# A change to a kernel

A Trainium2 kernel in raw Bass. Each change is traced through the code before it is run; then its result is given, and at the end why.

## The inputs

From the reference program:

~~~python
D_MODEL = 1024
BATCH = 1
SEQ = 256
DEPTH = 2
CHUNK = 64
N_A_LAYERS = DEPTH // 2
N_B_LAYERS = DEPTH - N_A_LAYERS
MIX_WIDTH = D_MODEL
MEM_TOKENS = 256
MEM_HEADS = 4
MEM_WIDTH = D_MODEL // 4
MEM_HEAD_DIM = MEM_WIDTH // MEM_HEADS
A_WIDTH = MIX_WIDTH - MEM_WIDTH
A_HEADS = 4
A_HEAD_DIM = A_WIDTH // A_HEADS
A_CONV = 4
B_HEAD_DIM = 64
B_HEADS = A_WIDTH // B_HEAD_DIM
B_WIDTH = B_HEADS * B_HEAD_DIM
BAND_CHUNKS = 9
BAND = BAND_CHUNKS * CHUNK
KV_PAD = BAND - CHUNK
MAX_REL = 128
REL_SIZE = MAX_REL + CHUNK
D_FF = ((8 * D_MODEL // 3 + 127) // 128) * 128
FFN_CONV = 3
A_IN = 4 * A_WIDTH + 2 * A_HEADS + MEM_WIDTH
B_IN = B_WIDTH + MEM_WIDTH
EPS = 1e-6
D_FF_2 = 2816
N_NORMS = 6
HEAD_DIM = 64
CONV_CH = 512
CONV_K = 31
SWA_HQ = 8
SWA_HKV = 2
SWA_G = SWA_HQ // SWA_HKV
WINDOW = 128
BLK = 128
FOX_H = 16
AB_IN = 2 * CONV_CH + SWA_HQ * HEAD_DIM + 2 * SWA_HKV * HEAD_DIM
AB_OUT = CONV_CH + SWA_HQ * HEAD_DIM
FOX_IN = 3 * FOX_H * HEAD_DIM + FOX_H
NEG = -1e30
def setup_inputs(seed=0):
    out = dict(first_inputs(seed))
    for name, value in second_inputs(seed + 1).items():
        if name != "x":
            out[name + "_2"] = value
    return out
def setup_inputs(seed=0):
    import zlib
    import numpy as np
    out = dict(_drawn_inputs(seed))
    spreads = {}
    factors = {'a_conv_b': 5.126, 'ffn_conv_b': 3.146, 'conv_ln_b_2': 3.628}
    for name, (base, spread) in spreads.items():
        noise = np.random.default_rng([zlib.crc32(name.encode()), seed]).standard_normal(out[name].shape)
        drawn = base * np.exp(spread * noise) if base else spread * noise
        out[name] = __import__('jax').numpy.asarray(drawn.astype(out[name].dtype))
    for name, factor in factors.items():
        out[name] = (out[name] * factor).astype(out[name].dtype)
    return out
~~~

## The kernel

This version passes the check below. Parts that the changes do not touch are left out, as marked.

~~~python
from contextlib import ExitStack
import concourse.bass as bass
from concourse import mybir
F32 = mybir.dt.float32
F32R = mybir.dt.float32r
BF16 = mybir.dt.bfloat16
ALU = mybir.AluOpType
ACT = mybir.ActivationFunctionType
AXX = mybir.AxisListType.X
P = 128
D = 1024
NCH = D // P
SEQ = 256
NTB = SEQ // P
HALF = 512
RING = 10
SLOTE = 1056
EPS = 1e-6
DFF = 2816
FW = 256
STEPS = DFF // FW
LAST = STEPS - 1
FCH = DFF // P
# ... lines 24 to 28 left out
DH = 64
# ... lines 30 to 41 left out
CAUSAL = 3 * P
GATES = 2 * A_HEADS
NARROW = 264
GROUPS = {"M0": (0, 4, 512), "M1": (4, 4, 512), "GQ": (8, 2, NARROW), "VO0": (10, 4, 512), "VO1": (14, 4, 512),
          "QK0": (18, 4, 512), "QK1": (22, 4, 512), "QK2": (26, 4, 512), "VO2": (30, 4, 512),
          "KV0": (108, 4, 512), "KV1": (112, 4, 512), "KV2": (116, 4, 512), "BIN0": (120, 4, 512), "BIN1": (124, 4, 512),
          "ABG": (268, 4, 512), "ABU": (272, 4, 512), "ABQ": (276, 4, 512), "ABK": (280, 2, 256),
          "FVB": (422, 2, NARROW), "FVA": (424, 2, NARROW), "FV0": (426, 4, 512),
          "FP0": (430, 4, 512), "FP1": (434, 4, 512), "FP2": (438, 4, 512), "FP3": (442, 4, 512)}
# ... lines 51 to 64 stand in the diff
OUT = {"a": (34, [6, 7, 0, 1, 2, 3, 4, 5], 2), "band": (128, [0, 1, 2, 3, 4, 5, 6, 7], 4),
       "swa": (282, [4, 5, 6, 7, 0, 1, 2, 3], 4), "fox": (446, [0, 1, 2, 3, 4, 5, 6, 7], 4)}
EVENTS = ["a", 0, "band", 1, 2, "swa", 3, 4, "fox", 5]
EV = {name: n for n, name in enumerate(EVENTS)}
POST = 4
FINAL = EV[1]
FREED = {}
def count_releases():
    n = 0
    for name in ORDER:
        a, ns, _ = GROUPS[name]
        for t in range(a, a + ns - 1):
# ... lines 77 to 93 stand in the diff
PARAM_TILES = 5
C_MIX, C_FFN, C_KV, C_FINAL, C_ACW, C_ACB, C_AHG = 0, 16, 32, 40, 48, 96, 108
C_NG2, C_LNG, C_LNB = 128, 224, 228
C_FCW = [256, 384]
C_FCB = [256 + 66, 384 + 66]
C_CW, C_CB = 512, 636
NORMS = {"a": (1, 1, 0, C_MIX), 0: (2, 2, 1, C_FFN), "kv": (3, 3, 2, C_KV), "band": (3, 4, 2, C_MIX + 8),
# ... lines 101 to 122 left out
def build(nc, x, mem, norm_mix_g, norm_ffn_g, a_w_in, a_gate_b, a_conv_w, a_conv_b, a_head_g, a_w_out,
# ... lines 124 to 128 left out
    with ctx:
        def sb(name, shape, dt=F32):
            return ctx.enter_context(nc.sbuf_tensor(name, shape, dt))
        def sem(name):
            return ctx.enter_context(nc.semaphore(name))
        w_hi = sb("w_hi", [P, RING, SLOTE], F32R)
        with nc.sbuf_tensor("raw", [P, RING, SLOTE], F32) as raw:
            pass
        w_lo = sb("w_lo", [P, RING, SLOTE], F32R)
        x_tok = sb("x_tok", [P, NTB, D])
# ... lines 139 to 146 stand in the diff
        qk = sb("qk", [P, 16, SEQ])
        vals = sb("vals", [P, NTB * D])
        mk = sb("mk", [P, 2, MCH, SEQ])
        mv = sb("mv", [P, 2, NTB, MCH * P])
        p_sb = sb("p_sb", [P, 2, 2 * 512])
        pt_sb = sb("pt_sb", [P, 2, 2 * 512])
        gpad = sb("gpad", [P, 2, 2 + SEQ])
        junk = sb("junk", [P, D], BF16)
        ident = sb("ident", [P, P])
        mean_c = sb("mean_c", [P, P])
        turn8 = sb("turn8", [P, P])
# ... lines 158 to 164 stand in the diff
        gate_b = sb("gate_b", [P, GATES])
        fox_b = sb("fox_b", [P, FOX_H])
        sink = sb("sink", [P, SWA_HQ])
        sink8 = sb("sink8", [P, SWA_HQ])
# ... lines 169 to 179 left out
        rx = sb("rx", [P, NTB])
        ssh = sb("ssh", [P, NTB, 2])
# ... lines 182 to 184 left out
        with nc.sbuf_tensor("aux", [P, B_HEADS * CAUSAL], F32) as aux:
# ... lines 186 to 206 left out
        hg = qk[:, 0:8, :].rearrange("p (b c) t -> p b (c t)", b=NTB)
        qm = qk[:, 14:16, :]
        sqv = tk[:, :, :].rearrange("p b (c t) -> p (b c) t", c=2)
        rstd_c = qk[:, 5, :]
        def diag(j):
            if j < 16:
                return qk[:, 8 + j // 2, j % 2 * P:(j % 2 + 1) * P]
# ... lines 214 to 220 stand in the diff
        hid_t = [p_sb[:, b, FW:2 * FW] for b in range(NTB)]
        gu_t = [p_sb[:, b, 0:2 * FW] for b in range(NTB)]
        gate_cv = [p_sb[:, b, 512:768].rearrange("p (k t) -> p k t", k=2) for b in range(NTB)]
        gate_f = [p_sb[:, b, 768:1024].rearrange("p (k t) -> p k t", k=2) for b in range(NTB)]
        hid_f = [pt_sb[:, b, 0:FW].rearrange("p (k t) -> p k t", k=2) for b in range(NTB)]
# ... lines 226 to 233 stand in the diff
            if kind == "mem0":
                return mem_out[:, part, c - ACH, :]
            return act_parts[:, part, c, :]
        def slot_size(t):
            return 4 * NARROW if t in NARROW_SLOTS else 2 * HALF
# ... lines 239 to 244 stand in the diff
        place, before = {}, {}
        for phase, ways in WAYS.items():
            for n, way in enumerate(ways):
                earlier = [k for k in range(n) if ways[k] == way]
                place[PAIR0[phase] + n] = two[way]
                before[PAIR0[phase] + n] = PAIR0[phase] + earlier[-1] + 1 if earlier else 0
        landed = [sem(f"landed{r}") for r in range(RING)]
        hi_done = sem("hi_done")
        lo_done = sem("lo_done")
        w_tm = sem("w_tm")
        w_dn = sem("w_dn")
        pj_full = [sem(f"pj_full{b}") for b in range(NTB)]
        pj_free = [sem(f"pj_free{b}") for b in range(NTB)]
        t_full = [sem(f"t_full{b}") for b in range(NTB)]
        t_free = [sem(f"t_free{b}") for b in range(NTB)]
        acc_full = sem("acc_full")
# ... lines 261 to 263 left out
        x_upd = sem("x_upd")
        x_fin = sem("x_fin")
        sq_x = sem("sq_x")
        std_x = sem("std_x")
        rx_done = sem("rx_done")
        sq_h = sem("sq_h")
        sum_h = sem("sum_h")
# ... lines 271 to 276 stand in the diff
        ff_cp = [sem(f"ff_cp{b}") for b in range(NTB)]
        ff_cv = [sem(f"ff_cv{b}") for b in range(NTB)]
        ident_ready = sem("ident_ready")
# ... lines 280 to 347 left out
        def cols(c0, c=0, n=1):
            return par[:, c0 + c:c0 + c + n]
        @block.sync
        def _(sp):
            def slot_free(t):
# ... lines 353 to 359 stand in the diff
                a, ns, n = GROUPS[name]
                k, v = NCH // ns, by_rows(w)
                for i in range(ns):
                    slot_free(a + i)
                    sp.dma_start(raw[:, (a + i) % RING, 0:k * n].rearrange("p (k n) -> p k n", k=k),
                                 v[:, i * k:(i + 1) * k, n0:n0 + n]).then_inc(landed[(a + i) % RING], 16)
            def out_rows(phase, w):
                first, order, _ = OUT[phase]
                for i, c in enumerate(order):
                    slot_free(first + i)
# ... lines 370 to 388 stand in the diff
            for b in range(NTB):
                sp.dma_start(x_tok[:, b, :], x[0, b * P:(b + 1) * P, :]).then_inc(x_in[b], 16)
            group("M1", mem_w_kv[1], 0)
# ... lines 392 to 396 left out
            sp.wait_ge(tabr_ready, 1)
            sp.dma_start(tab_dram, tabr).then_inc(tab_out, 16)
            group("VO2", a_w_in[0], 2 * A_WIDTH + 2 * HALF)
            out_rows("a", a_w_out[0])
            def load_relb():
                sp.wait_ge(acc_full, 4 * EV["a"] + 4)
                sp.wait_ge(tab_out, 16)
# ... lines 404 to 417 left out
            out_rows("swa", ab_w_out_2[0])
            def swap_keys():
                for b in range(NTB):
# ... lines 421 to 427 stand in the diff
            fv = by_rows(fox_w_in_2[0])
            for m in range(4):
                for i in range(4):
                    t = GROUPS[f"FP{m}"][0] + i
                    slot_free(t)
                    dst = raw[:, t % RING, 0:2 * HALF].rearrange("p (k n) -> p k n", k=2)
                    for part in range(2):
                        n0 = part * D + m * SEQ
                        sp.dma_start(dst[:, :, part * SEQ:(part + 1) * SEQ], fv[:, 2 * i:2 * i + 2, n0:n0 + SEQ]).then_inc(landed[t % RING], 16)
            out_rows("fox", fox_w_out_2[0])
            ffn(5, ffn_w_gate_2[1, 1], 0, ffn_w_up_2[1, 1], 0, ffn_w_down_2[1, 1])
            for b in range(NTB):
                for half in range(2):
                    sp.wait_ge(x_upd, 4 * EV[5] + 2 * b + half + 1)
                    sp.dma_start(out[0, b * P:(b + 1) * P, half * HALF:(half + 1) * HALF],
                                 x_tok[:, b, half * HALF:(half + 1) * HALF]).then_inc(stored, 16)
# ... lines 444 to 538 left out
        def _(act):
            split = [0]
            def splits(upto):
                while split[0] <= min(upto, SLOTS - 1):
                    t = split[0]
                    act.wait_ge(landed[t % RING], LANDED[t])
                    n = slot_size(t)
                    nc.scalar.copy(w_hi[:, t % RING, 0:n], raw[:, t % RING, 0:n]).then_inc(hi_done, 1)
                    split[0] += 1
            def fetch_table(function):
                nc.scalar.activation(fetch[:, :], eps[:, 0:1], function)
            def moment_x(ni, b):
# ... lines 551 to 554 left out
                else:
                    act.wait_ge(x_upd, 4 * (ni - 1 if ni <= N_FINAL else ni - 2) + 2 * b + 2)
                nc.scalar.activation(junk[:, :], x_tok[:, b, :], ACT.Square, accum_out=ssx[:, b:b + 1]).then_inc(sq_x, 1)
                act.wait_ge(sq_x, 2 * ni + b + 1)
                nc.scalar.activation(ssx[:, b:b + 1], ssx[:, b:b + 1], ACT.Sqrt, bias=eps[:, 0:1], scale=1.0 / D).then_inc(std_x, 1)
            def moment_h(e, b):
# ... lines 561 to 571 stand in the diff
            def normed_hi(key, b):
                idx, inst, ni, col = NORMS[key]
                for half in range(2):
                    act.wait_ge(xt_full, 4 * idx + 2 * b + half + 1)
                    for c in range(4 * half, 4 * half + 4):
                        nc.scalar.activation(act_part(0, c, b), acc[b][half][:, c % 4 * P:(c % 4 + 1) * P], ACT.Copy,
                                             scale=cols(col, c)).then_inc(ah, 1)
            def arrive(e, key, table):
                first = OUT[EVENTS[e]][0] + NCH if EVENTS[e] in OUT else FFN_AT[EVENTS[e]] + 6 * STEPS
# ... lines 581 to 596 left out
            def rx_ready(key, b):
                act.wait_ge(rx_done, 2 * NORMS[key][2] + b + 1)
            def whole(name, b):
# ... lines 600 to 656 stand in the diff
                return nc.scalar.activation(tk[:, b, 0:n], pj[b][:, at:at + n], ACT.Copy, scale=rx[:, b:b + 1])
            def to_values(b, at, lo, n):
                return nc.scalar.activation(vtok[:, b, at:at + n], pj[b][:, lo:lo + n], ACT.Copy, scale=rx[:, b:b + 1])
            def turned(name, dst, b, n):
                act.wait_ge(t_full[b], TI[name] + 1)
                nc.scalar.copy(dst, tb[b][:, 0:n * P].rearrange("p (k t) -> p k t", k=n)).then_inc(t_free[b], 1)
            def exps(phase, n):
# ... lines 664 to 669 left out
                for half in range(2):
                    src = place[g][:, half * 512:] if kind[:3] in ("mem", "ban") else s_sb[:, g % 2, half * 512:]
                    for b, (lo, hi) in enumerate(cuts(kind)):
                        c = 2 * half + b
                        ins = nc.scalar.activation(p_sb[:, g % 2, half * 512 + lo:half * 512 + hi], src[:, lo:hi], ACT.Exp,
                                                   bias=sm[:, c:c + 1], scale=DH ** -0.5, accum_out=sm[:, 4 + c:5 + c])
# ... lines 676 to 953 left out
        def _(dve):
            chain = [0]
            split = [0]
            def step(ins):
                chain[0] += 1
                ins.then_inc(dve_step, 1)
                dve.wait_ge(dve_step, chain[0])
            def splits(upto):
                while split[0] <= min(upto, SLOTS - 1):
                    t = split[0]
                    dve.wait_ge(hi_done, t + 1)
                    r, n = t % RING, slot_size(t)
                    nc.vector.tensor_tensor(w_lo[:, r, 0:n], raw[:, r, 0:n], w_hi[:, r, 0:n], ALU.subtract).then_inc(lo_done, 1)
                    split[0] += 1
            def root_x(ni, b):
                dve.wait_ge(std_x, 2 * ni + b + 1)
                nc.vector.reciprocal(rx[:, b:b + 1], ssx[:, b:b + 1]).then_inc(rx_done, 1)
            def rx_ready(key, b):
                dve.wait_ge(rx_done, 2 * NORMS[key][2] + b + 1)
            def normed_lo(key, b):
                idx, inst, ni, col = NORMS[key]
                for half in range(2):
                    dve.wait_ge(ah, 16 * inst + 8 * b + 4 * half + 4)
                    for c in range(4 * half, 4 * half + 4):
                        nc.vector.scalar_tensor_tensor(out=act_part(1, c, b), in0=acc[b][half][:, c % 4 * P:(c % 4 + 1) * P],
                                                       scalar=cols(col, c), in1=act_part(0, c, b), op0=ALU.mult,
                                                       op1=ALU.subtract).then_inc(al, 1)
            def rows(half):
                return slice(half * HALF, (half + 1) * HALF)
            def residual(e, b):
                p = e - POST
# ... lines 985 to 997 stand in the diff
                    for half in range(2):
                        nc.vector.scalar_tensor_tensor(out=x_tok[:, b, rows(half)], in0=hg[:, b, rows(half)], scalar=rs[:, b:b + 1],
                                                       in1=x_tok[:, b, rows(half)], op0=ALU.mult, op1=ALU.add).then_inc(x_upd, 1)
            def final_norm(b):
                root_x(N_FINAL, b)
                dve.wait_ge(rx_done, 2 * N_FINAL + b + 1)
                dve.wait_ge(x_upd, 4 * FINAL + 2 * b + 2)
                dve.wait_ge(gain_in, 16)
                for half in range(2):
                    nc.vector.scalar_tensor_tensor(out=x_tok[:, b, rows(half)], in0=x_tok[:, b, rows(half)], scalar=rx[:, b:b + 1],
                                                   in1=post_g[:, rows(half)], op0=ALU.mult, op1=ALU.mult).then_inc(x_fin, 1)
            def arrive(e, key):
                first = OUT[EVENTS[e]][0] + NCH if EVENTS[e] in OUT else FFN_AT[EVENTS[e]] + 6 * STEPS
                ni = NORMS[key][2]
                for b in range(NTB):
# ... lines 1013 to 1018 left out
                    if b == 0:
                        splits(first + 3)
                root_x(ni, 1)
# ... lines 1022 to 1086 stand in the diff
                                             tb[b][:, at * P:(at + n) * P].rearrange("p (k t) -> p k t", k=n))
            def scores(phase, n):
                kind, h, _ = PAIRS[phase][n]
                g = PAIR0[phase] + n
# ... lines 1091 to 1459 left out
        def _(pe):
            def mm(dst, a, w, start, stop):
                return nc.tensor.matmul(dst, a, w, start=start, stop=stop, skip_group_check=True)
            def slot_ready(t):
                pe.wait_ge(lo_done, t + 1)
            def whole_slot(t, k):
                n = slot_size(t) // k
                return [w[:, t % RING, 0:k * n].rearrange("p (k n) -> p k n", k=k) for w in (w_hi, w_lo)]
            def project(name, b):
                a, ns, n = GROUPS[name]
                per = NCH // ns
                if GI[name]:
                    pe.wait_ge(pj_free[b], GI[name])
                for k in range(NCH):
                    t = a + k // per
                    if k % per == 0:
                        slot_ready(t)
                    hi, lo = whole_slot(t, per)
                    mm(pj[b][:, 0:n], act_part(0, k, b), hi[:, k % per, :], k == 0, False)
                    mm(pj[b][:, 0:n], act_part(0, k, b), lo[:, k % per, :], False, False)
                    ins = mm(pj[b][:, 0:n], act_part(1, k, b), hi[:, k % per, :], False, k == NCH - 1)
                    if b and k % per == per - 1 and k < NCH - 1:
                        ins.then_inc(w_tm, 1)
                ins.then_inc(pj_full[b], 1)
            def first_project(name, b, key, mid=None):
                a, ns, n = GROUPS[name]
                per, inst = NCH // ns, NORMS[key][1]
                if GI[name]:
                    pe.wait_ge(pj_free[b], GI[name])
                for k in range(NCH):
                    if k % per == 0:
                        slot_ready(a + k // per)
                    hi, lo = whole_slot(a + k // per, per)
                    pe.wait_ge(ah, 16 * inst + 8 * b + k + 1)
                    mm(pj[b][:, 0:n], act_part(0, k, b), hi[:, k % per, :], k == 0, False)
                    mm(pj[b][:, 0:n], act_part(0, k, b), lo[:, k % per, :], False, False)
                if mid:
                    mid()
                for k in range(NCH):
                    hi, lo = whole_slot(a + k // per, per)
                    pe.wait_ge(al, 16 * inst + 8 * b + k + 1)
                    ins = mm(pj[b][:, 0:n], act_part(1, k, b), hi[:, k % per, :], False, k == NCH - 1)
                    if b and k % per == per - 1 and k < NCH - 1:
                        ins.then_inc(w_tm, 1)
                ins.then_inc(pj_full[b], 1)
            def turn(name, b, n, src=None):
                pe.wait_ge(pj_free[b], GI[name] + 1)
                if TI[name]:
                    pe.wait_ge(t_free[b], TI[name])
                src = tk[:, b, :] if src is None else src
                for c in range(n):
                    ins = nc.tensor.transpose(tb[b][:, c * P:(c + 1) * P], src[:, c * P:(c + 1) * P], ident[:, :])
                ins.then_inc(t_full[b], 1)
            def turn_x(key, b):
                idx = NORMS[key][0]
                for half in range(2):
                    if idx == 1:
                        pe.wait_ge(x_in[b], 16)
                    elif idx - 2 == FINAL:
                        pe.wait_ge(x_fin, 2 * b + half + 1)
                    else:
                        pe.wait_ge(x_upd, 4 * (idx - 2) + 2 * b + half + 1)
                    for c in range(4):
                        ins = nc.tensor.transpose(acc[b][half][:, c * P:(c + 1) * P],
# ... lines 1524 to 1539 stand in the diff
                            end = s == LAST and k == 1
                            mm(acc[b][half], h_hi, hi[:, half, :], s == 0 and k == 0, False)
                            mm(acc[b][half], h_hi, lo[:, half, :], False, False)
                            ins = mm(acc[b][half], h_lo, hi[:, half, :], False, end)
                            if end:
                                ins.then_inc(acc_full, 1)
# ... lines 1546 to 1578 stand in the diff
                    c, t = order[i], first + i
                    slot_ready(t)
                    ready(c, b)
                    hi, lo = whole_slot(t, 2)
# ... lines 1583 to 1585 left out
                    for half in range(2):
# ... lines 1587 to 1589 left out
                        if end:
                            ins.then_inc(acc_full, 1)
                    if b and not end:
                        ins.then_inc(w_dn, 1)
# ... lines 1594 to 1969 left out
~~~

## The check

Each version is built for the chip and then run in the instruction-level simulator with its race detector on. The run must end, and the outputs must be finite and agree with the reference within bounds. A version can fail by a data race, a semaphore race, a deadlock, NaN or inf, wrong values, a read of memory that it has not written, or a refusal by the build. The simulator fills memory that was never written with NaN and refuses most reads of bytes that still belong to an earlier tile.

## Change 1, to the kernel above

~~~diff
--- before.py
+++ after.py
@@ -51,14 +51,17 @@
 FFN_AT = [42, 136, 202, 290, 356, 454]
 SLOTS = 520
 for f in range(6):
-    for s in range(STEPS):
-        GROUPS[(f, s)] = (FFN_AT[f] + 6 * s, 4, 512)
-def steps(f):
-    return [(f, s) for s in range(STEPS)]
+    GROUPS[("ffn", f)] = (FFN_AT[f], 4, 512)
+def gate_slots(f, s):
+    return FFN_AT[f] + 4 + 6 * (s - 1)
+def down_slots(f, s):
+    return gate_slots(f, s + 1) + 4 if s < LAST else FFN_AT[f] + 64
+def later(f, s):
+    return LAST * f + s
 NARROW_SLOTS = {a + i for a, ns, n in GROUPS.values() if n == NARROW for i in range(ns)}
-ORDER = ["M0", "M1", "GQ", "VO0", "VO1", "QK0", "QK1", "QK2", "VO2"] + steps(0) + \
-        ["KV0", "KV1", "KV2", "BIN0", "BIN1"] + steps(1) + steps(2) + ["ABG", "ABU", "ABQ", "ABK"] + steps(3) + steps(4) + \
-        ["FVB", "FVA", "FV0", "FP0", "FP1", "FP2", "FP3"] + steps(5)
+ORDER = ["M0", "M1", "GQ", "VO0", "VO1", "QK0", "QK1", "QK2", "VO2"] + [("ffn", 0)] + \
+        ["KV0", "KV1", "KV2", "BIN0", "BIN1"] + [("ffn", 1)] + [("ffn", 2)] + ["ABG", "ABU", "ABQ", "ABK"] + [("ffn", 3)] + [("ffn", 4)] + \
+        ["FVB", "FVA", "FV0", "FP0", "FP1", "FP2", "FP3"] + [("ffn", 5)]
 GI = {name: n for n, name in enumerate(ORDER)}
 TI = {name: n for n, name in enumerate(g for g in ORDER if g not in
                                        ("VO0", "VO1", "VO2", "KV2", "ABG", "FVB", "FVA", "FV0"))}
@@ -77,17 +80,24 @@
             n += 1
             FREED[t] = ("tm", n)
         FREED[a + ns - 1] = ("pj", GI[name] + 1)
+        if name[0] == "ffn":
+            for s in range(1, STEPS):
+                for part in range(2):
+                    t = gate_slots(name[1], s) + 2 * part
+                    n += 1
+                    FREED[t] = ("tm", n)
+                    FREED[t + 1] = ("gu", 2 * later(name[1], s) - 1 + part)
     n = 0
     for e, name in enumerate(EVENTS):
         slots = [OUT[name][0] + i for i in range(NCH)] if name in OUT else \
-            [FFN_AT[name] + 6 * s + 4 + k for s in range(STEPS) for k in range(2)]
+            [down_slots(name, s) + k for s in range(STEPS) for k in range(2)]
         for t in slots[:-1]:
             n += 1
             FREED[t] = ("dn", n)
         FREED[slots[-1]] = ("acc", 4 * e + 4)
 count_releases()
 def split_in_two(t):
-    return any(a <= t < a + 6 * STEPS and (t - a) % 6 < 4 for a in FFN_AT) or 430 <= t < 446
+    return any(a <= t < a + 4 for a in FFN_AT) or 430 <= t < 446
 LANDED = []
 for t in range(SLOTS):
     LANDED.append((LANDED[t - RING] if t >= RING else 0) + (32 if split_in_two(t) else 16))
@@ -139,8 +149,9 @@
         act_parts = sb("act_parts", [P, 2, NCH, SEQ], F32R)
         with nc.sbuf_tensor("tk", [P, NTB, HALF], F32) as tk:
             pass
-        hid_parts = sb("hid_parts", [P, 2, 2, SEQ], F32R)
-        hid_last = sb("hid_last", [P, 2, 2, P], F32R)
+        hid_even = sb("hid_even", [P, 2, 2, SEQ], F32R)
+        hid_odd = sb("hid_odd", [P, 2, 2, SEQ], F32R)
+        rstd = sb("rstd", [P, SEQ])
         with nc.sbuf_tensor("post_g", [P, D], F32) as post_g:
             pass
         mem_out = sb("mem_out", [P, 2, MCH, SEQ], F32R)
@@ -158,7 +169,6 @@
         tri = sb("tri", [P, 2 * P])
         causal = sb("causal", [P, CAUSAL])
         dist = sb("dist", [P, CAUSAL])
-        diag_end = sb("diag_end", [P, P])
         fetch = sb("fetch", [P, 1])
         eps = sb("eps", [P, 2])
         par = sb("par", [P, PARAM_TILES * P])
@@ -214,7 +224,7 @@
             if j < 30:
                 at = (j - 16) // 7 * D + P + (j - 16) % 7 * P
                 return vals[:, at:at + P]
-            return diag_end[:, :]
+            return turn8[:, :]
         vaug = vals[:, 0:NTB * A_HEADS * VA].rearrange("p (b h e) -> p b h e", b=NTB, h=A_HEADS)
         vtok = vals[:, :].rearrange("p (b f) -> p b f", b=NTB)
         gate_t = [p_sb[:, b, 0:FW] for b in range(NTB)]
@@ -226,8 +236,15 @@
         conv_gate = [p_sb[:, b, 0:HALF] for b in range(NTB)]
         def act_part(part, c, b):
             return act_parts[:, part, c, b * P:(b + 1) * P]
+        gate_all = pt_sb[:, 0, 512:1024].rearrange("p (k t) -> p k t", k=2)
+        gate_cv_all = pt_sb[:, 1, 512:1024].rearrange("p (k t) -> p k t", k=2)
+        gate_act = p_sb[:, 0, 0:512].rearrange("p (k t) -> p k t", k=2)
+        hid_all = p_sb[:, 0, 512:1024].rearrange("p (k t) -> p k t", k=2)
+        rstd2 = rstd[:, :].rearrange("p (a t) -> p a t", a=1).to_broadcast([P, 2, SEQ])
+        def hid_whole(s, part):
+            return (hid_odd if s % 2 else hid_even)[:, part, :, :]
         def hid_part(s, b, part):
-            return hid_last[:, part, :, :] if s == LAST and b == 1 else hid_parts[:, part, :, b * P:(b + 1) * P]
+            return hid_whole(s, part)[:, :, b * P:(b + 1) * P]
         def out_whole(kind, c, part):
             if kind == "fox" and c < 4:
                 return fox_parts[:, part, c, :]
@@ -239,6 +256,8 @@
         two = [ctx.enter_context(nc.psum_tensor(f"two{j}", [P, 1024], F32)) for j in range(4)]
         bank = [two[j // 2][:, j % 2 * 512:(j % 2 + 1) * 512] for j in range(8)]
         acc = [[bank[0], bank[1]], [bank[2], bank[3]]]
+        def gate_up(s, part):
+            return bank[(4 if s % 2 else 6) + part]
         pj, tb, st = bank[4:6], bank[6:8], bank[3]
         def hm_turned(b, c):
             return (pj if b else tb)[c // 4][:, c % 4 * P:(c % 4 + 1) * P]
@@ -271,6 +290,15 @@
         std_h = sem("std_h")
         hg_done = sem("hg_done")
         gain_in = sem("gain_in")
+        gu_full = sem("gu_full")
+        rstd_ps = sem("rstd_ps")
+        ff_raw = sem("ff_raw")
+        ff_tap0 = sem("ff_tap0")
+        ff_conv = sem("ff_conv")
+        ff_act = sem("ff_act")
+        ff_hid = sem("ff_hid")
+        ff_hid_hi = sem("ff_hid_hi")
+        ff_hid_lo = sem("ff_hid_lo")
         ff_ga = [sem(f"ff_ga{b}") for b in range(NTB)]
         ff_hi = [sem(f"ff_hi{b}") for b in range(NTB)]
         ff_lo = [sem(f"ff_lo{b}") for b in range(NTB)]
@@ -353,7 +381,7 @@
                 if t < RING:
                     return
                 kind, n = FREED[t - RING]
-                sp.wait_ge({"tm": w_tm, "pj": pj_full[1], "dn": w_dn, "acc": acc_full}[kind], n)
+                sp.wait_ge({"tm": w_tm, "pj": pj_full[1], "gu": gu_full, "dn": w_dn, "acc": acc_full}[kind], n)
             def by_rows(w):
                 return w.rearrange("(k p) n -> p k n", p=P)
             def group(name, w, n0):
@@ -370,19 +398,28 @@
                     sp.dma_start(raw[:, (first + i) % RING, 0:D], w[c * P:(c + 1) * P, :]).then_inc(landed[(first + i) % RING], 16)
             def ffn(f, w_gate, g0, w_up, u0, w_down, between=None):
                 gv, uv = by_rows(w_gate), by_rows(w_up)
-                for s in range(STEPS):
+                for i in range(4):
+                    t = FFN_AT[f] + i
+                    slot_free(t)
+                    dst = raw[:, t % RING, 0:2 * HALF].rearrange("p (k n) -> p k n", k=2)
+                    sp.dma_start(dst[:, :, 0:FW], gv[:, 2 * i:2 * i + 2, g0:g0 + FW]).then_inc(landed[t % RING], 16)
+                    sp.dma_start(dst[:, :, FW:2 * FW], uv[:, 2 * i:2 * i + 2, u0:u0 + FW]).then_inc(landed[t % RING], 16)
+                for s in range(STEPS + 1):
                     if between and s in between:
                         between[s]()
-                    for i in range(4):
-                        t = FFN_AT[f] + 6 * s + i
-                        slot_free(t)
-                        dst = raw[:, t % RING, 0:2 * HALF].rearrange("p (k n) -> p k n", k=2)
-                        sp.dma_start(dst[:, :, 0:FW], gv[:, 2 * i:2 * i + 2, g0 + s * FW:g0 + (s + 1) * FW]).then_inc(landed[t % RING], 16)
-                        sp.dma_start(dst[:, :, FW:2 * FW], uv[:, 2 * i:2 * i + 2, u0 + s * FW:u0 + (s + 1) * FW]).then_inc(landed[t % RING], 16)
-                    for k in range(2):
-                        t = FFN_AT[f] + 6 * s + 4 + k
-                        slot_free(t)
-                        sp.dma_start(raw[:, t % RING, 0:D], w_down[(2 * s + k) * P:(2 * s + k + 1) * P, :]).then_inc(landed[t % RING], 16)
+                    if 1 <= s < STEPS:
+                        for part, (v, n0) in enumerate(((gv, g0), (uv, u0))):
+                            for i in range(2):
+                                t = gate_slots(f, s) + 2 * part + i
+                                slot_free(t)
+                                sp.dma_start(raw[:, t % RING, 0:2 * HALF].rearrange("p (k n) -> p k n", k=4),
+                                             v[:, 4 * i:4 * i + 4, n0 + s * FW:n0 + (s + 1) * FW]).then_inc(landed[t % RING], 16)
+                    if s:
+                        for k in range(2):
+                            t = down_slots(f, s - 1) + k
+                            slot_free(t)
+                            c = 2 * (s - 1) + k
+                            sp.dma_start(raw[:, t % RING, 0:D], w_down[c * P:(c + 1) * P, :]).then_inc(landed[t % RING], 16)
             for b in range(NTB):
                 sp.dma_start(mem_tok[:, b, :], mem[0, b * P:(b + 1) * P, :]).then_inc(mem_in[b], 16)
             group("M0", mem_w_kv[0], 0)
@@ -421,7 +458,8 @@
                     sp.wait_ge(t_free[b], TI["ABK"] + 1)
                 sp.dma_start(kswap[0:64, :], qk[64:128, 4, :]).then_inc(kswap_in, 16)
                 sp.dma_start(kswap[64:128, :], qk[0:64, 4, :]).then_inc(kswap_in, 16)
-            ffn(3, ffn_w_gate_2[0, 1], 0, ffn_w_up_2[0, 1], 0, ffn_w_down_2[0, 1], {0: swap_keys})
+            swap_keys()
+            ffn(3, ffn_w_gate_2[0, 1], 0, ffn_w_up_2[0, 1], 0, ffn_w_down_2[0, 1])
             ffn(4, ffn_w_gate_2[1, 0], 0, ffn_w_up_2[1, 0], 0, ffn_w_down_2[1, 0])
             for name, n0 in (("FVB", 2824), ("FVA", 2560), ("FV0", 2048)):
                 group(name, fox_w_in_2[0], n0)
@@ -561,11 +599,12 @@
                 p, scale = e - POST, (1.0 if EVENTS[e] in OUT else 4.0) / D
                 bias = eps[:, 0:1] if EVENTS[e] in OUT else eps[:, 1:2]
                 act.wait_ge(acc_full, 4 * e + 2 * b + 1)
-                nc.scalar.activation(junk[:, 0:HALF], acc[b][0], ACT.Square, accum_out=ssh[:, b, 0:1]).then_inc(sq_h, 1)
+                gain = 1.0 if EVENTS[e] in OUT else rx[:, b:b + 1]
+                nc.scalar.activation(junk[:, 0:HALF], acc[b][0], ACT.Square, scale=gain, accum_out=ssh[:, b, 0:1]).then_inc(sq_h, 1)
                 act.wait_ge(sq_h, 4 * p + 2 * b + 1)
                 nc.scalar.activation(msh[:, b:b + 1], ssh[:, b, 0:1], ACT.Identity, bias=bias, scale=scale).then_inc(sum_h, 1)
                 act.wait_ge(acc_full, 4 * e + 2 * b + 2)
-                nc.scalar.activation(junk[:, HALF:D], acc[b][1], ACT.Square, accum_out=ssh[:, b, 1:2]).then_inc(sq_h, 1)
+                nc.scalar.activation(junk[:, HALF:D], acc[b][1], ACT.Square, scale=gain, accum_out=ssh[:, b, 1:2]).then_inc(sq_h, 1)
                 act.wait_ge(sq_h, 4 * p + 2 * b + 2)
                 act.wait_ge(sum_h, 2 * p + b + 1)
                 nc.scalar.activation(msh[:, b:b + 1], ssh[:, b, 1:2], ACT.Sqrt, bias=msh[:, b:b + 1], scale=scale).then_inc(std_h, 1)
@@ -600,57 +639,55 @@
                 act.wait_ge(pj_full[b], GI[name] + 1)
             def ffn(f, conv):
                 first = FFN_AT[f]
-                def silu(s, b):
-                    whole((f, s), b)
-                    if s == 0:
-                        rx_ready(f, b)
+                def silu(b):
+                    whole(("ffn", f), b)
+                    rx_ready(f, b)
                     nc.scalar.activation(gate_t[b], pj[b][:, 0:FW], ACT.Silu, scale=rx[:, b:b + 1]).then_inc(ff_ga[b], 1)
-                def hid_hi(s, b):
-                    act.wait_ge(t_full[b], TI[(f, s)] + 1)
-                    nc.scalar.copy(hid_part(s, b, 0), tb[b][:, 0:2 * P].rearrange("p (k t) -> p k t", k=2)).then_inc(ff_hi[b], 1)
-                def take(s, b):
-                    whole((f, s), b)
-                    if s == 0:
-                        rx_ready(f, b)
-                    nc.scalar.activation(gu_t[b], pj[b], ACT.Copy, scale=rx[:, b:b + 1]).then_inc(pj_free[b], 1)
-                def conv_hid(s, b):
-                    n = STEPS * f + s
-                    act.wait_ge(t_full[b], TI[(f, s)] + 1)
-                    if n:
-                        act.wait_ge(ff_cv[1], n)
+                def hid_hi(b):
+                    act.wait_ge(t_full[b], TI[("ffn", f)] + 1)
+                    nc.scalar.copy(hid_part(0, b, 0), tb[b][:, 0:2 * P].rearrange("p (k t) -> p k t", k=2)).then_inc(ff_hi[b], 1)
+                def take(b):
+                    whole(("ffn", f), b)
+                    rx_ready(f, b)
+                    nc.scalar.activation(gu_t[b][:, 0:FW], pj[b][:, 0:FW], ACT.Copy, scale=rx[:, b:b + 1])
+                    nc.scalar.copy(gu_t[b][:, FW:2 * FW], pj[b][:, FW:2 * FW]).then_inc(pj_free[b], 1)
+                def conv_hid(b):
+                    act.wait_ge(t_full[b], TI[("ffn", f)] + 1)
+                    if f:
+                        act.wait_ge(ff_cv[1], f)
                     nc.scalar.copy(gpad[:, :, 2 + b * P:2 + (b + 1) * P],
                                    tb[b][:, 0:2 * P].rearrange("p (k t) -> p k t", k=2)).then_inc(ff_cp[b], 1)
-                    act.wait_ge(ff_cv[b], n + 1)
+                    act.wait_ge(ff_cv[b], f + 1)
                     nc.scalar.activation(gate_f[b], gate_cv[b], ACT.Silu).then_inc(ff_ga[b], 1)
-                    act.wait_ge(t_free[b], TI[(f, s)] + 1)
-                    nc.scalar.copy(hid_part(s, b, 0), hid_f[b]).then_inc(ff_hi[b], 1)
+                    act.wait_ge(t_free[b], TI[("ffn", f)] + 1)
+                    nc.scalar.copy(hid_part(0, b, 0), hid_f[b]).then_inc(ff_hi[b], 1)
                 go, out_of = (take, conv_hid) if conv else (silu, hid_hi)
-                go(0, 0)
+                go(0)
                 splits(first + 7)
-                go(0, 1)
+                go(1)
                 splits(first + 9)
-                out_of(0, 0)
-                go(1, 0)
-                out_of(0, 1)
-                out_of(1, 0)
-                splits(first + 13)
-                go(1, 1)
-                out_of(1, 1)
-                splits(first + 19)
-                for s in range(2, LAST):
-                    go(s, 0)
-                    splits(first + 6 * s + 7)
-                    out_of(s, 0)
-                    splits(first + 6 * s + 9)
-                    go(s, 1)
-                    splits(first + 6 * s + 11)
-                    out_of(s, 1)
-                    splits(first + 6 * s + 13)
-                go(LAST, 0)
-                splits(first + 6 * LAST + 7)
-                out_of(LAST, 0)
-                go(LAST, 1)
-                out_of(LAST, 1)
+                out_of(0)
+                out_of(1)
+                for s in range(1, STEPS):
+                    n = later(f, s)
+                    act.wait_ge(ff_raw, n)
+                    if conv:
+                        if n > 1:
+                            act.wait_ge(ff_act, n - 1)
+                        for k in range(2):
+                            c = 2 * s + k
+                            ins = nc.scalar.activation(gate_cv_all[:, k, :], gate_all[:, k, :], ACT.Identity,
+                                                       bias=cols(C_FCB[f], c), scale=cols(C_FCW[f] + 2 * FCH, c))
+                        ins.then_inc(ff_tap0, 1)
+                        splits(gate_slots(f, s) + 7)
+                        act.wait_ge(ff_conv, n)
+                    if n > 1:
+                        act.wait_ge(ff_hid, n - 1)
+                    nc.scalar.activation(gate_act, gate_cv_all if conv else gate_all, ACT.Silu).then_inc(ff_act, 1)
+                    splits(gate_slots(f, s) + 9)
+                    act.wait_ge(ff_hid, n)
+                    nc.scalar.copy(hid_whole(s, 0), hid_all).then_inc(ff_hid_hi, 1)
+                    splits(gate_slots(f, s) + 11)
             def to_tk(name, key, b, n=HALF, at=0):
                 whole(name, b)
                 rx_ready(key, b)
@@ -985,13 +1022,17 @@
                 if e < POST:
                     for half in range(2):
                         dve.wait_ge(acc_full, 4 * e + 2 * b + half + 1)
-                        nc.vector.tensor_tensor(x_tok[:, b, rows(half)], acc[b][half], x_tok[:, b, rows(half)], ALU.add).then_inc(x_upd, 1)
+                        nc.vector.scalar_tensor_tensor(out=x_tok[:, b, rows(half)], in0=acc[b][half],
+                                                       scalar=1.0 if EVENTS[e] in OUT else rx[:, b:b + 1],
+                                                       in1=x_tok[:, b, rows(half)], op0=ALU.mult, op1=ALU.add).then_inc(x_upd, 1)
                 else:
                     if b == 0:
                         dve.wait_ge(gain_in, 16 * (p + 2))
                     for half in range(2):
                         dve.wait_ge(sq_h, 4 * p + 2 * b + half + 1)
-                        nc.vector.tensor_tensor(hg[:, b, rows(half)], acc[b][half], post_g[:, rows(half)], ALU.mult).then_inc(hg_done, 1)
+                        nc.vector.scalar_tensor_tensor(out=hg[:, b, rows(half)], in0=acc[b][half],
+                                                       scalar=1.0 if EVENTS[e] in OUT else rx[:, b:b + 1],
+                                                       in1=post_g[:, rows(half)], op0=ALU.mult, op1=ALU.mult).then_inc(hg_done, 1)
                     dve.wait_ge(std_h, 2 * p + b + 1)
                     step(nc.vector.reciprocal(rs[:, b:b + 1], msh[:, b:b + 1]))
                     dve.wait_ge(hg_done, 4 * p + 2 * b + 2)
@@ -1022,65 +1063,68 @@
                 splits(first + 5)
             def ffn(f, conv):
                 first = FFN_AT[f]
-                def gated(s, b):
-                    if s == 0:
-                        rx_ready(f, b)
-                    dve.wait_ge(ff_ga[b], STEPS * f + s + 1)
-                    nc.vector.scalar_tensor_tensor(out=hid_t[b], in0=pj[b][:, FW:2 * FW], scalar=rx[:, b:b + 1], in1=gate_t[b],
-                                                   op0=ALU.mult, op1=ALU.mult).then_inc(pj_free[b], 1)
-                def hid_lo(s, b):
-                    dve.wait_ge(ff_hi[b], STEPS * f + s + 1)
-                    nc.vector.tensor_tensor(hid_part(s, b, 1), tb[b][:, 0:2 * P].rearrange("p (k t) -> p k t", k=2), hid_part(s, b, 0),
+                def gated(b):
+                    dve.wait_ge(ff_ga[b], f + 1)
+                    nc.vector.tensor_tensor(hid_t[b], pj[b][:, FW:2 * FW], gate_t[b], ALU.mult).then_inc(pj_free[b], 1)
+                def hid_lo(b):
+                    dve.wait_ge(ff_hi[b], f + 1)
+                    nc.vector.tensor_tensor(hid_part(0, b, 1), tb[b][:, 0:2 * P].rearrange("p (k t) -> p k t", k=2), hid_part(0, b, 0),
                                             ALU.subtract).then_inc(t_free[b], 1)
-                def conv_hid(s, b):
-                    n = STEPS * f + s
-                    dve.wait_ge(ff_cp[b], n + 1)
+                def conv_hid(b):
+                    dve.wait_ge(ff_cp[b], f + 1)
                     for k in range(2):
-                        c = 2 * s + k
                         ins = nc.vector.tensor_scalar(gate_cv[b][:, k, :], gpad[:, k, 2 + b * P:2 + (b + 1) * P],
-                                                      cols(C_FCW[f] + 2 * FCH, c), cols(C_FCB[f], c), ALU.mult, ALU.add)
+                                                      cols(C_FCW[f] + 2 * FCH, k), cols(C_FCB[f], k), ALU.mult, ALU.add)
                     for j in (1, 0):
                         step(ins)
                         for k in range(2):
                             ins = nc.vector.scalar_tensor_tensor(out=gate_cv[b][:, k, :], in0=gpad[:, k, j + b * P:j + (b + 1) * P],
-                                                                 scalar=cols(C_FCW[f] + j * FCH, 2 * s + k), in1=gate_cv[b][:, k, :],
+                                                                 scalar=cols(C_FCW[f] + j * FCH, k), in1=gate_cv[b][:, k, :],
                                                                  op0=ALU.mult, op1=ALU.add)
                     ins.then_inc(ff_cv[b], 1)
-                    dve.wait_ge(ff_ga[b], n + 1)
+                    dve.wait_ge(ff_ga[b], f + 1)
                     nc.vector.tensor_tensor(hid_f[b], gate_f[b], tb[b][:, 2 * P:4 * P].rearrange("p (k t) -> p k t", k=2),
                                             ALU.mult).then_inc(t_free[b], 1)
-                    dve.wait_ge(ff_hi[b], n + 1)
-                    nc.vector.tensor_tensor(hid_part(s, b, 1), hid_f[b], hid_part(s, b, 0), ALU.subtract).then_inc(ff_lo[b], 1)
-                def go(s, b):
-                    if not conv:
-                        gated(s, b)
+                    dve.wait_ge(ff_hi[b], f + 1)
+                    nc.vector.tensor_tensor(hid_part(0, b, 1), hid_f[b], hid_part(0, b, 0), ALU.subtract).then_inc(ff_lo[b], 1)
                 out_of = conv_hid if conv else hid_lo
-                go(0, 0)
+                if not conv:
+                    gated(0)
                 splits(first + 7)
-                go(0, 1)
+                if not conv:
+                    gated(1)
                 splits(first + 9)
-                out_of(0, 0)
-                go(1, 0)
-                out_of(0, 1)
-                out_of(1, 0)
-                splits(first + 13)
-                go(1, 1)
-                out_of(1, 1)
-                splits(first + 19)
-                for s in range(2, LAST):
-                    go(s, 0)
-                    splits(first + 6 * s + 7)
-                    out_of(s, 0)
-                    splits(first + 6 * s + 9)
-                    go(s, 1)
-                    splits(first + 6 * s + 11)
-                    out_of(s, 1)
-                    splits(first + 6 * s + 13)
-                go(LAST, 0)
-                splits(first + 6 * LAST + 7)
-                out_of(LAST, 0)
-                go(LAST, 1)
-                out_of(LAST, 1)
+                dve.wait_ge(rstd_ps, f + 1)
+                step(nc.vector.tensor_copy(rstd[:, :], acc[0][0][:, 0:SEQ]))
+                out_of(0)
+                out_of(1)
+                for s in range(1, STEPS):
+                    n = later(f, s)
+                    dve.wait_ge(gu_full, 2 * n - 1)
+                    if n > 1:
+                        dve.wait_ge(ff_act, n - 1)
+                    nc.vector.tensor_tensor(gate_all, gate_up(s, 0).rearrange("p (k t) -> p k t", k=2), rstd2, ALU.mult).then_inc(ff_raw, 1)
+                    if conv:
+                        splits(gate_slots(f, s) + 7)
+                        dve.wait_ge(ff_tap0, 10 * f + s)
+                        for back in (1, 2):
+                            for k in range(2):
+                                ins = nc.vector.scalar_tensor_tensor(
+                                    out=gate_cv_all[:, k, back:SEQ], in0=gate_all[:, k, 0:SEQ - back],
+                                    scalar=cols(C_FCW[f] + (2 - back) * FCH, 2 * s + k), in1=gate_cv_all[:, k, back:SEQ],
+                                    op0=ALU.mult, op1=ALU.add)
+                            if back == 1:
+                                step(ins)
+                        ins.then_inc(ff_conv, 1)
+                    splits(gate_slots(f, s) + 9)
+                    dve.wait_ge(gu_full, 2 * n)
+                    dve.wait_ge(ff_act, n)
+                    if n > 1:
+                        dve.wait_ge(ff_hid_lo, n - 1)
+                    nc.vector.tensor_tensor(hid_all, gate_act, gate_up(s, 1).rearrange("p (k t) -> p k t", k=2), ALU.mult).then_inc(ff_hid, 1)
+                    dve.wait_ge(ff_hid_hi, n)
+                    nc.vector.tensor_tensor(hid_whole(s, 1), hid_all, hid_whole(s, 0), ALU.subtract).then_inc(ff_hid_lo, 1)
+                    splits(gate_slots(f, s) + 11)
             def turned(name, dst, b, at, n):
                 dve.wait_ge(t_full[b], TI[name] + 1)
                 return nc.vector.tensor_copy(dst[:, :, b * P:(b + 1) * P],
@@ -1524,16 +1568,44 @@
                                                   x_tok[:, b, (4 * half + c) * P:(4 * half + c + 1) * P], ident[:, :])
                     ins.then_inc(xt_full, 1)
             def ffn(f, conv):
-                def turn_hid(s, b):
-                    turn((f, s), b, 4 if conv else 2, gu_t[b] if conv else hid_t[b])
-                def down(s, b, halves):
-                    if conv:
-                        pe.wait_ge(ff_lo[b], STEPS * f + s + 1)
+                def turn_hid(b):
+                    turn(("ffn", f), b, 4 if conv else 2, gu_t[b] if conv else hid_t[b])
+                def spread_rstd():
+                    for b in range(NTB):
+                        pe.wait_ge(rx_done, 2 * NORMS[f][2] + b + 1)
+                        ins = nc.tensor.matmul(acc[0][0][:, b * P:(b + 1) * P], rx[:, b:b + 1].to_broadcast([P, P]), ident[:, :],
+                                               start=True, stop=True, skip_group_check=True)
+                    ins.then_inc(rstd_ps, 1)
+                def gate_or_up(s, part):
+                    n, dst = later(f, s), gate_up(s, part)
+                    if s >= 3:
+                        pe.wait_ge(ff_hid if part else ff_raw, n - 2)
+                    elif s == 2:
+                        pe.wait_ge(t_free[part], TI[("ffn", f)] + 1)
                     else:
-                        pe.wait_ge(t_free[b], TI[(f, s)] + 1)
-                    for half in halves:
+                        pe.wait_ge(pj_free[part], GI[("ffn", f)] + 1)
+                    for i in range(2):
+                        t = gate_slots(f, s) + 2 * part + i
+                        slot_ready(t)
+                        hi, lo = whole_slot(t, 4)
+                        for k in range(4):
+                            for m in range(2):
+                                c, d = 4 * i + k, dst[:, m * SEQ:(m + 1) * SEQ]
+                                w = slice(m * P, (m + 1) * P)
+                                mm(d, hi[:, k, w], act_parts[:, 0, c, :], c == 0 and m == 0, False)
+                                mm(d, hi[:, k, w], act_parts[:, 1, c, :], False, False)
+                                ins = mm(d, lo[:, k, w], act_parts[:, 0, c, :], False, c == NCH - 1)
+                        ins.then_inc(gu_full if i else w_tm, 1)
+                def down(s, b):
+                    if s:
+                        pe.wait_ge(ff_hid_lo, later(f, s))
+                    elif conv:
+                        pe.wait_ge(ff_lo[b], f + 1)
+                    else:
+                        pe.wait_ge(t_free[b], TI[("ffn", f)] + 1)
+                    for half in range(2):
                         for k in range(2):
-                            t = FFN_AT[f] + 6 * s + 4 + k
+                            t = down_slots(f, s) + k
                             slot_ready(t)
                             hi, lo = whole_slot(t, 2)
                             h_hi, h_lo = hid_part(s, b, 0)[:, k, :], hid_part(s, b, 1)[:, k, :]
@@ -1546,33 +1618,22 @@
                             elif b and half:
                                 ins.then_inc(w_dn, 1)
                 turn_x(f, 0)
-                first_project((f, 0), 0, f, lambda: turn_x(f, 1))
-                first_project((f, 0), 1, f)
-                turn_hid(0, 0)
-                project((f, 1), 0)
-                turn_hid(0, 1)
-                down(0, 0, (0, 1))
-                turn_hid(1, 0)
-                project((f, 1), 1)
-                down(0, 1, (0, 1))
-                down(1, 0, (0, 1))
-                turn_hid(1, 1)
-                for s in range(2, LAST):
-                    project((f, s), 0)
-                    down(s - 1, 1, (0, 1))
-                    turn_hid(s, 0)
-                    project((f, s), 1)
-                    down(s, 0, (0, 1))
-                    turn_hid(s, 1)
-                project((f, LAST), 0)
-                down(LAST - 1, 1, (0,))
-                turn_hid(LAST, 0)
-                project((f, LAST), 1)
-                down(LAST, 0, (0,))
-                turn_hid(LAST, 1)
-                down(LAST, 0, (1,))
-                down(LAST - 1, 1, (1,))
-                down(LAST, 1, (0, 1))
+                first_project(("ffn", f), 0, f, lambda: turn_x(f, 1))
+                first_project(("ffn", f), 1, f)
+                spread_rstd()
+                turn_hid(0)
+                gate_or_up(1, 0)
+                turn_hid(1)
+                gate_or_up(1, 1)
+                for s in range(1, LAST):
+                    down(s - 1, 0)
+                    down(s - 1, 1)
+                    gate_or_up(s + 1, 0)
+                    gate_or_up(s + 1, 1)
+                down(LAST - 1, 0)
+                down(LAST, 0)
+                down(LAST - 1, 1)
+                down(LAST, 1)
             def project_out(phase, ready, between=None):
                 first, order, early = OUT[phase]
                 def chunk(i, b):
~~~

### Trace

**1. The hunks.**
- Top: eleven groups per feed-forward become one, `("ffn", f)`. `gate_slots`, `down_slots`, `later` are new.
- `count_releases`: new kind "gu". `split_in_two` keeps only the first four slots.
- SBUF: `hid_parts`, `hid_last`, `diag_end` go; `hid_even`, `hid_odd`, `rstd` come; `diag(30)` becomes `turn8`.
- Views: `gate_all`, `gate_cv_all` in `pt_sb`; `gate_act`, `hid_all` in `p_sb`; `gate_up` on banks 4-7.
- Nine semaphores; SP load order; `swap_keys` hoisted.
- `moment_h` and `residual` multiply by `rx`.
- ACT, DVE and PE `ffn` rewritten: step 0 token-major, steps 1-10 feature-major.

**2. Slot numbers.** f=0: first group 42-45; `gate_slots(0,1)`=46, so 46-49; `down_slots(0,0)`=50,51; s=2 gives 52-55, down(1) 56,57; s=10 gives 100-103, down(9) 104,105; down(10)=42+64=106,107. That is 66 slots, none doubled, and SP visits them ascending. The new gate slots get one DMA of 4×256 elements, 16 increments, and `split_in_two` excludes them. Size 1024 equals `slot_size`, and `whole_slot(t, 4)` gives n=256.

**3. Release counts.** Do `FREED` numbers match PE order? `ins.then_inc(gu_full if i else w_tm, 1)`: per part, the first slot raises `w_tm`, the second `gu_full`. s=1 part 0 makes `gu_full` 1 = 2·1−1+0; part 1 makes 2; f=1, s=1 has n=11 and 21. For `w_dn`, b=1 order is down(0,1)…down(8,1), down(9,1), down(10,1), ascending as counted; the last slot raises `acc_full` instead. `acc_full` comes as b=0 halves, then b=1 halves, as readers expect. The Trainium skill's TensorE page says matmuls complete in program order, so each count covers what precedes it.

**4. Can the ring stall?** Slot t needs t−10. ACT and DVE split to first+9 before `out_of`; these need only previous-event slots. s=1: `splits(gate_slots+7)` = first+11 needs first, first+1 (`w_tm` of the first group); +13 needs first+3 (`pj_full`); +15 needs first+5 (`gu_full` 1), already met because `ff_raw` 1 followed it. s=2: first+19 needs first+9, released by down(0,1), which PE issues before gate(2), whose completion `ff_raw` 2 implies. s=10: `gate_slots`=first+58; first+65 needs 55, first+67 needs 57 (down(8), before gate(10)), first+69 needs 59 (`gu_full` of part 0). All are earlier events. PE needs gate(s+1)'s slots through `gate_slots(s)+9`, which both engines split before or while finishing s. In the conv order, ACT issues tap 0 before its splits and DVE splits before waiting `ff_tap0`; no cycle.

**5. PSUM banks 4-7.** Gate(1) takes `pj` after `pj_free[part]` ≥ GI+1; gate(2) takes `tb` after `t_free[part]` ≥ TI+1. In the plain path `t_free` follows `ff_hi`, so ACT's read is done; in the conv path it follows `ff_cp` through the chain. Gate(3) reuses 4 after `ff_raw` n−2 and 5 after `ff_hid` n−2. The next phase reuses `pj` with only its `pj_free` count; but down(10) waited `ff_hid_lo` for s=10, which DVE raises after its last reads of banks 4-7.

**6. Written bits.** Is m=1 with no start an accumulation on stale data? `c == 0 and m == 0` starts only m=0, clearing the bank's bits; the first m=1 matmul then overwrites its clear columns, as the Trainium skill's PSUM page states for matmuls without `first_mm`. It belongs to the same sequence, so nothing clears m=0 again.

**7. Bank 0 and `rstd`.** The matmul computes sum over k of rx[k]·ident[k,n] = rx[n] on every partition: the token scale. fp32 operands in SBUF, output in PSUM. Bank 0 still held the transposed x; PE waited `al` for all of b=0, hence after ACT's and DVE's reads. DVE copies after `rstd_ps` and waits through `step`. down(0,0) restarts bank 0 only after `t_free[0]` or `ff_lo[0]`, raised by DVE later than that wait. `rx` is read after `rx_done`.

**8. Arithmetic.** Old hidden was silu(rx·g)·rx·u. Now u is left raw: `gated` drops rx, `take` scales only the gate half, steps 1-10 use `rstd2` on the gate alone. The lost rx factor is per token and linear through the down product; `residual` supplies it for e<4 and in `hg`, and `Square` takes scale=rx. Does rx still belong to f there? `root_x(ni, b)` depends on `std_x`, hence on `x_upd` of the same b. DVE in the conv path has no `rx_ready`, but `rstd_ps` follows PE's wait on both `rx_done` values.

**9. Convolution, s≥1.** ACT writes tap 2 plus bias over all 256 columns; DVE adds back=1 with offset FCH and back=2 with offset 0, matching j=1 and j=0. The first `back` columns get nothing, equal to zero padding. `step` separates the two read-modify-writes. `ff_tap0` ≥ 10f+s holds as only f=0 and 1 have coefficients. `gpad`'s wait `ff_cv[1]` ≥ f likewise counts one per feed-forward.

**10. Buffer reuse.** `gate_act` covers `gate_t[0]`, `hid_t[0]`, `gu_t[0]`; ACT passed `t_full[0]`, so PE's transposes have read `hid_t[0]` or, in the conv path, `gu_t[0]`, and DVE's `gated` has read `gate_t[0]`, since PE waited for its `pj_free[0]` before them. `hid_all` covers `gate_cv[0]`, `gate_f[0]`; DVE passed `ff_hi` after both were read. `gate_all` rewrite waits `ff_act` n−1; `gate_act` rewrite waits `ff_hid` n−1; `hid_all` rewrite waits `ff_hid_lo` n−1 and has passed `ff_hid_hi` n−1.

`hid_even` at s=2 overwrites step 0: ACT waits `ff_hid` n, DVE waited `gu_full` 2n, and gate(2) follows down(0,1) on PE. At s=10 the same holds with down(8). `hid_even` shares the freed `tk` bytes, 4096 each, as `hid_parts` did; later `tk` writers in the printed code wait `pj_full` of a project issued after down(10).

**11. Operands.** `gate_up` with `rstd2` or `gate_act` is one PSUM input and one SBUF input on DVE, within the PSUM page's limit of one. ACT gets [P,1] scales and biases. The stationary broadcast of `rx` has step 0; the Trainium skill gives no rule against that for fp32.

**12. Space and `turn8`.** Old 4096+2048+512 = 6656 bytes; new 4096+4096+1024 = 9216: growth 2560. The total cannot be formed; allocations at lines 169-206 are left out in part. `turn8` is also read in left-out lines; whether any read follows the writing of `diag(30)` cannot be settled here. `swap_keys()` stays ahead of ffn(3)'s first load, where key 0 had put it. The other `between` keys stand in left-out lines.

**13. Weighing.** No printed line yields a fault. The riskiest new access is ACT's write of `hid_whole(s, 0)` over bytes PE read for s−2; it is closed by `dve.wait_ge(gu_full, 2 * n)` ahead of `ff_hid`. Residual doubt lies in `turn8` and the 2560 bytes. The forecast is that the version will pass.

Verdict before the run: it passes the check (chance of passing: 77 in 100).

### Result

The version passed the check. It also gave the right result on a Trainium2 chip.

## Why change 1 passed

A near version deadlocked:

~~~text
DeadlockException: Deadlock detected!
simulate(): machine quiescent with 44 timeline(s) still parked — deadlock:
  core 0 I-1317: parked on SemWait { wait: SyncWait { sync_type: semaphore, id: 171, ant_name: Some("h_max"), wait_mode: sem_ge_imm, wait_value: Some(11), wait_reg: None }, receive_overhead_ns: 35 }
  core 0 I-13377: parked on SemWait { wait: SyncWait { sync_type: semaphore, id: 208, ant_name: Some("kswap_in"), wait_mode: sem_ge_imm, wait_value: Some(32), wait_reg: None }, receive_overhead_ns: 29 }
[cut]
~~~

From that version to this one:

~~~diff
--- before.py
+++ after.py
@@ -459,5 +459,6 @@
                 sp.dma_start(kswap[0:64, :], qk[64:128, 4, :]).then_inc(kswap_in, 16)
                 sp.dma_start(kswap[64:128, :], qk[0:64, 4, :]).then_inc(kswap_in, 16)
-            ffn(3, ffn_w_gate_2[0, 1], 0, ffn_w_up_2[0, 1], 0, ffn_w_down_2[0, 1], {0: swap_keys})
+            swap_keys()
+            ffn(3, ffn_w_gate_2[0, 1], 0, ffn_w_up_2[0, 1], 0, ffn_w_down_2[0, 1])
             ffn(4, ffn_w_gate_2[1, 0], 0, ffn_w_up_2[1, 0], 0, ffn_w_down_2[1, 0])
             for name, n0 in (("FVB", 2824), ("FVA", 2560), ("FV0", 2048)):
~~~

The easiest place to break was the SP queue before `ffn(3)`. The new `ffn` runs `for i in range(4)` with `slot_free(t)` and the first group's DMAs before the loop that calls `between[s]()`. Key 0, which used to precede every load, would now follow slots 290-293.

Those need slots 280-283. 280 and 281 belong to `ABK`. 282 and 283 are the first `"swa"` output slots, `FREED` as `("dn", n)`: PE must run that output projection. SP would wait for it with both `kswap` DMAs still behind in its queue.

The near version shows the result: an instruction parked on `kswap_in` at 32, which is the two DMAs of 16 in `swap_keys`. The only differing lines are the hoist. The near version puts only the waits and loads of slots 290-293 ahead of the two DMAs, so SP stood among them, likely at 292; the `h_max` wait of 11 is likely downstream. The printed part of the message shows no slot wait and does not say what holds `h_max`, and the consumer of `kswap_in` is left out.

In this version `swap_keys()` stands after `out_rows("swa", ...)` and before `ffn(3, ...)`. The loads just before it, slots 282-289, need only 272-279, the `ABU` and `ABQ` slots, and its own wait is `t_free[b]` at `TI["ABK"] + 1`. The deciding rule comes from the code: SP issues in order, so a DMA must not stand behind a slot wait that depends on it.

The trace in hindsight. The forecast was right, but the deciding place got one sentence: step 12's "`swap_keys()` stays ahead of ffn(3)'s first load, where key 0 had put it". That is true, yet the cycle it avoids was not traced. Step 4's ring check stayed inside `ffn` and did not follow 290-293 back to 280-283, and step 13 named another access as riskiest.

Step 12 left open `turn8` and the 2560 added bytes. The pass settles that the space suffices and that no fault from `turn8` showed in that run; the chip result was also right. Steps 10 and 12 rested partly on left-out lines (later `tk` writers, the other `between` keys), and step 11 closed the step-0 stationary operand on the absence of a rule.

To carry over. When a loader with a between-steps callback gains loads ahead of its loop, check whether a callback keyed to the first step now sits behind slot waits, and trace those slots' releases back to see whether they need the callback's own DMA.
